# A change to a kernel

A Trainium2 kernel in raw Bass. Each change is traced through the code before it is run; then its result is given, and at the end why.

## The inputs

From the reference program:

~~~python
D_MODEL = 2048
BATCH = 1
SEQ = 256
DEPTH = 1
CHUNK = 64
EPS = 1e-6
M_HEADS = 4
M_DV = 256
M_DQK = 128
M_WIDTH = M_HEADS * M_DV
M_QK_WIDTH = M_HEADS * M_DQK
C_WIDTH = 1024
C_GROUPS = 8
C_KERNEL = 3
D_FF = 5504
F_KERNEL = 3
SPLIT_SIZES = (M_QK_WIDTH, M_QK_WIDTH, M_WIDTH, M_WIDTH, M_HEADS, M_HEADS,
               C_WIDTH, C_WIDTH, C_WIDTH, D_MODEL, D_MODEL)
IN_WIDTH = sum(SPLIT_SIZES)
F_GATE_OFFSET = 2 * M_QK_WIDTH + 2 * M_WIDTH + M_HEADS
DEPTH_2 = 2
N_MIXERS = 2
NORM_EPS = 1e-6
GLA_HEADS = 4
GLA_QK = D_MODEL // 2
GLA_V = D_MODEL
GLA_DK = GLA_QK // GLA_HEADS
GLA_DV = GLA_V // GLA_HEADS
GLA_GATE_RANK = 16
GLA_GATE_TAU = 16.0
GLA_CHUNK = 64
GLA_IN = 2 * GLA_QK + 2 * GLA_V + GLA_GATE_RANK
MLA_HEADS = 16
MLA_Q_RANK = 512
MLA_KV_RANK = 512
MLA_NOPE = 128
MLA_ROPE = 64
MLA_V = 128
MLA_WIDTH = MLA_HEADS * MLA_V
MLA_IN = MLA_Q_RANK + MLA_KV_RANK + MLA_ROPE + MLA_WIDTH
ROPE_THETA = 10000.0
Q_BLOCK = 128
_drawn_inputs = setup_inputs
def setup_inputs(seed=0):
    out = dict(first_inputs(seed))
    for name, value in second_inputs(seed + 1).items():
        if name != "x":
            out[name + "_2"] = value
    return out
def setup_inputs(seed=0):
    import zlib
    import numpy as np
    out = dict(_drawn_inputs(seed))
    spreads = {}
    factors = {'mlstm_head_g': 4.639, 'norm_ffn_g': 2.7, 'ffn_conv_b': 2.699}
    for name, (base, spread) in spreads.items():
        noise = np.random.default_rng([zlib.crc32(name.encode()), seed]).standard_normal(out[name].shape)
        drawn = base * np.exp(spread * noise) if base else spread * noise
        out[name] = __import__('jax').numpy.asarray(drawn.astype(out[name].dtype))
    for name, factor in factors.items():
        out[name] = (out[name] * factor).astype(out[name].dtype)
    return out
~~~

## The kernel

This version passes the check below. Parts that the changes do not touch are left out, as marked.

~~~python
from contextlib import ExitStack
import concourse.bass as bass
from concourse import mybir
P = 128
T = 256
D = 2048
KT = D // P
CHUNK = 64
PI = 3.14159265358979
PI_INSIDE = 3.1415925
EPS = 1e-6
M_HEADS, M_DV, M_DQK = 4, 256, 128
C_TILES = 1024 // P
D_FF = 5504
F_TILES = D_FF // P
G_HEADS, G_DK, G_DV, G_RANK, G_TAU = 4, 256, 512, 16, 16.0
A_HEADS, A_RANK, A_NOPE, A_ROPE, A_V = 16, 512, 128, 64, 128
A_TILES = A_RANK // P
HALF = A_ROPE // 2
UNIT = 1024
RING = 4
PHASES = [
# ... lines 23 to 36 left out
N_CHUNKS = sum(n * units for _, n, units, *_ in PHASES) // 2
PARAMS = [
# ... lines 39 to 43 left out
N_PARAMS = sum(n for _, n in PARAMS)
def program(nc, x_in, stream_in, params_in, v_bias_in, gk2_in, positions_in, out):
    fp32, fp32r, i32 = mybir.dt.float32, mybir.dt.float32r, mybir.dt.int32
    ALU = mybir.AluOpType
    ACT = mybir.ActivationFunctionType
    AX = mybir.AxisListType.X
# ... lines 50 to 53 left out
    def count(which, name, i, j):
        start, per = base[name]
        k = start[which] + j
        return k if i is None else i * per[which] + k
    def unit_of(name, i, j):
        start, per = base[name]
        k = start[0] + j
        if i is None:
            return k, k % RING, k // RING
        assert per[0] % RING == 0
        return i * per[0] + k, k % RING, i * (per[0] // RING) + k // RING
    ctx = ExitStack()
    with ctx:
        def sb(name, shape, dt=fp32):
            return ctx.enter_context(nc.sbuf_tensor(name, shape, dt))
        def sem(name):
            return ctx.enter_context(nc.semaphore(name))
# ... lines 71 to 74 left out
        n_hi = sb("n_hi", [P, KT, T], fp32r)
        n_lo = sb("n_lo", [P, KT, T], fp32r)
        par = sb("par", [P, N_PARAMS])
        normed = sb("normed", [P, 4, T])
# ... lines 79 to 91 left out
            def __init__(self, at):
                self.at = at
            def place(self, name, shape, dt=fp32):
                n = 4
                for s in shape[1:]:
                    n *= s
                t = nc.alloc_sbuf_tensor_at(name, shape, dt, offset=self.at)
                self.at += -(-n // 32) * 32
                assert self.at <= arena_end, (name, self.at - arena_end)
                return t
# ... lines 102 to 203 left out
        mo_hi = a.place("mo_hi", [P, KT, T], fp32r)
        mo_lo = a.place("mo_lo", [P, KT, T], fp32r)
# ... lines 206 to 217 left out
        a_out = a.place("a_out", [P, 4, T])
        row_max = a.place("row_max", [P, 2, 2])
        neg_max = a.place("neg_max", [P, 2, 2])
        row_sum = a.place("row_sum", [P, 2, 2])
        row_inv = a.place("row_inv", [P, 2, 2])
        a = Arena(y2_at)
        latent = a.place("latent", [P, 2 * A_TILES, T])
# ... lines 225 to 232 left out
        logits = a.place("logits", [P, 2, 3 * P])
        probs = a.place("probs", [P, 2, 3 * P])
        a = Arena(arena_start + 4 * 2 * C_TILES * T)
        pos_i = a.place("pos_i", [P, T], i32)
# ... lines 237 to 241 left out
        def pcols(name):
            at = 0
            for n, k in PARAMS:
                if n == name:
                    return par[:, at:at + k]
                at += k
# ... lines 248 to 252 left out
        def gains(name):
            return pcols(name).rearrange("p (i m) -> p i m", m=2)
        def fours(columns):
            return columns.rearrange("p (g m) -> p g m", m=4)
        def pb(name):
            return ctx.enter_context(nc.psum_tensor(name, [P, 512], fp32))
# ... lines 259 to 262 left out
        x_loaded = [sem(f"x_loaded{g}") for g in range(KT // 4)]
        gains_ready = sem("gains_ready")
        squares_ready = sem("squares_ready")
        bias_loaded = sem("bias_loaded")
        pos_loaded = sem("pos_loaded")
        gk2_loaded = sem("gk2_loaded")
        raw_ready = [sem("raw_ready0"), sem("raw_ready1")]
        hi_ready = sem("hi_ready")
        lo_ready = sem("lo_ready")
        unit_done = sem("unit_done")
        acc_taken = [sem("acc_taken0"), sem("acc_taken1")]
        tok_taken = sem("tok_taken")
        const_ready = sem("const_ready")
        sq_ready = sem("sq_ready")
        sq_added = sem("sq_added")
        stat_ready = sem("stat_ready")
        std_ready = sem("std_ready")
        rstd_ready = sem("rstd_ready")
        normed_ready = sem("normed_ready")
        nhi_ready = sem("nhi_ready")
        act_ready = sem("act_ready")
        scaled_ready = sem("scaled_ready")
        x_normed = sem("x_normed")
        mean_ready = sem("mean_ready")
        x_added = sem("x_added")
        x_added_pool = sem("x_added_pool")
        stored = sem("stored")
        dve_step = sem("dve_step")
        act_step = sem("act_step")
        pool_step = sem("pool_step")
        rows_ready = sem("rows_ready")
        rows_t_ready = sem("rows_t_ready")
        row_pre = sem("row_pre")
        row_log = sem("row_log")
        a_col_ready = sem("a_col_ready")
        bcast_ready = sem("bcast_ready")
        bcast_taken = sem("bcast_taken")
        decay_masked = sem("decay_masked")
        scores_ready = sem("scores_ready")
        st_ready = sem("st_ready")
        pv_ready = sem("pv_ready")
        den_ready = sem("den_ready")
        h_ready = sem("h_ready")
# ... lines 306 to 326 left out
        gk_taken = sem("gk_taken")
        glog_ready = sem("glog_ready")
        gcum_ready = sem("gcum_ready")
        restart_ready = sem("restart_ready")
        rank_ones = sem("rank_ones")
# ... lines 332 to 334 left out
        decays_ready = sem("decays_ready")
# ... lines 336 to 360 left out
        inv_ready = sem("inv_ready")
        probs_ready = sem("probs_ready")
# ... lines 363 to 366 left out
        mohi_ready = sem("mohi_ready")
        molo_ready = sem("molo_ready")
        block = ctx.enter_context(nc.Block())
        def taken(eng, b, name, i, j):
            eng.wait_ge(acc_taken[b], count(1 + b, name, i, j + 1))
        class Chain:
            def __init__(self, eng, steps):
                self.eng, self.steps, self.n = eng, steps, 0
                self.i, self.per, self.start = None, 0, 0
            def loop(self, i, per):
                self.i, self.per, self.start = i, per, self.n
            def done(self, iterations):
                assert self.n - self.start == self.per, (self.n - self.start, self.per)
                self.n = self.start + iterations * self.per
                self.i = None
            def step(self, ins):
                ins.then_inc(self.steps, 1)
                self.n += 1
            def wait(self):
                self.eng.wait_ge(self.steps, self.n if self.i is None else self.i * self.per + self.n)
            def link(self, ins):
                self.step(ins)
                self.wait()
        NORM = {n: k for k, n in enumerate(["mix", "ffn", "out", "pre0", "post0", "pre1", "post1"])}
        STAT = {n: k for k, n in enumerate(["mix", "ffn", "out", "post0", "pre1", "post1"])}
        POOLED = {n: k for k, n in enumerate(["ffn", "out", "post0", "post1"])}
        TO_ACT = {n: k for k, n in enumerate(["mix", "ffn", "pre0", "pre1"])}
# ... lines 394 to 413 left out
        def _(pe):
            def unit(name, i, j):
                u, s, _ = unit_of(name, i, j)
                pe.wait_ge(lo_ready, u + 1)
                return s
            def bank(b, name, i, j):
                uses = count(1 + b, name, i, j)
                if i is not None or uses:
                    pe.wait_ge(acc_taken[b], uses)
                return acc[b]
            def tile(out, s, c, hi, lo, k, first, last):
                wc = slice(c * P, (c + 1) * P)
                nc.tensor.matmul(out, w_hi[:, s, wc], hi[:, k, :], start=first, stop=False)
                nc.tensor.matmul(out, w_hi[:, s, wc], lo[:, k, :], start=False, stop=False)
                return nc.tensor.matmul(out, w_lo[:, s, wc], hi[:, k, :], start=False, stop=last)
            def feature_tile(name, i, j, b, use, hi, lo, wait_act=None, ready=None):
                o = bank(b, name, i, use)[:, 0:T]
                for n in range(2):
                    s = unit(name, i, j + n)
                    for c in range(8):
                        if wait_act is not None and c % 4 == 0:
                            pe.wait_ge(act_ready, wait_act * KT + 8 * n + c + 4)
                        if ready is not None and c % 4 == 0:
                            pe.wait_ge(ready[0], (8 * n + c + 4) // ready[1])
                        last = tile(o, s, c, hi, lo, 8 * n + c, n + c == 0, 8 * n + c == KT - 1)
                    last.then_inc(unit_done, 1)
            def token_tiles(name, i, j, units, per_unit, width, hi, lo, k0=0):
                n_k = units * per_unit
                uses = count(3, name, i, 0)
                if i is not None or uses:
                    pe.wait_ge(tok_taken, 2 * uses)
                for n in range(units):
                    s = unit(name, i, j + n)
                    for c in range(per_unit):
                        k = n * per_unit + c
                        wc = slice(c * width, (c + 1) * width)
                        for t in range(2):
                            tt = slice(t * P, (t + 1) * P)
                            o = tok[t][:, 0:width]
                            nc.tensor.matmul(o, hi[:, k0 + k, tt], w_hi[:, s, wc], start=k == 0, stop=False)
                            nc.tensor.matmul(o, hi[:, k0 + k, tt], w_lo[:, s, wc], start=False, stop=False)
                            last = nc.tensor.matmul(o, lo[:, k0 + k, tt], w_hi[:, s, wc], start=False,
                                                    stop=k == n_k - 1)
                    last.then_inc(unit_done, 1)
            def norm_sum(n):
                pe.wait_ge(sq_added, KT * (POOLED[n] + 1))
                nc.tensor.matmul(att[3][:, 0:T], ones[:, :], sumsq[:, :], start=True, stop=True)\
                    .then_inc(stat_ready, 1)
            def norm_sum_all(n):
                for k in range(KT):
                    if k % 4 == 0:
                        pe.wait_ge(squares_ready, (n == "pre1") * KT // 4 + k // 4 + 1)
                    last = nc.tensor.matmul(att[3][:, 0:T], ones[:, :], squares_all[:, k, :],
                                            start=k == 0, stop=k == KT - 1)
                last.then_inc(stat_ready, 1)
# ... lines 469 to 533 left out
            def up(i):
                for m in range(2):
                    feature_tile("wup", i, 2 * m, 1 - m, 0, n_hi, n_lo, wait_act=1)
# ... lines 537 to 562 left out
            with pe.Fori(0, G_HEADS) as i:
                for n in range(4):
                    feature_tile("gla", i, 2 * n, n % 2, n // 2, n_hi, n_lo)
                token_tiles("gla", i, 8, 8, 2, G_DV, n_hi, n_lo)
                pe.wait_ge(gk_taken, G_HEADS)
                pe.wait_ge(qx_ready, 4 * i + 4)
                pe.wait_ge(kk_ready, 2 * i + 2)
# ... lines 570 to 608 left out
            def latent_sum(n):
                pe.wait_ge(lsq_added, A_TILES * (n + 1))
                if n:
                    pe.wait_ge(lstd_ready, 1)
                nc.tensor.matmul(att[3][:, 0:T], ones[:, :], l_sumsq[:, n, :], start=True, stop=True)\
                    .then_inc(lstat_ready, 1)
# ... lines 615 to 621 left out
            def pair_tile(i, j, b, use, k0):
                pe.wait_ge(c_ready, k0 + A_TILES)
                o = bank(b, "mla", i, use)
                s = unit("mla", i, j)
                for c in range(8):
                    m, k = divmod(c, A_TILES)
                    last = tile(o[:, m * T:(m + 1) * T], s, c, c_hi, c_lo, k0 + k, k == 0,
                                k == A_TILES - 1)
                return last
            def scores(i, n):
                pe.wait_ge(ptr_ready, 4 * i + max(n - 1, 0))
                for t, (at, width) in enumerate(((0, P), (P, T))):
                    tt = slice(t * P, (t + 1) * P)
                    o = att[n % 2][:, at:at + width]
                    nc.tensor.matmul(o, qn[:, n, tt], kn[:, n, 0:width], start=True, stop=False)
                    nc.tensor.matmul(o, q_rope[:, 0, tt], kr_m[:, 0, n, 0:width], start=False, stop=False)
                    last = nc.tensor.matmul(o, q_rope[:, 1, tt], kr_m[:, 1, n, 0:width],
                                            start=False, stop=True)
                last.then_inc(logits_ready, 1)
            def transposes(i, n):
                pe.wait_ge(probs_ready, 4 * i + n + 1)
                for b in range(3):
                    last = nc.tensor.transpose(att[n % 2][:, b * P:(b + 1) * P],
                                               probs[:, n % 2, b * P:(b + 1) * P], ident[:, :])
                last.then_inc(ptp_ready, 1)
            def outputs(i, n):
                pe.wait_ge(aout_ready, 4 * i + 2 * (n // 2))
                pe.wait_ge(ptr_ready, 4 * i + n + 1)
                o = att[2 + n % 2][:, 0:T]
                vv = slice(n * A_V, (n + 1) * A_V)
                nc.tensor.matmul(o, va[:, 0, vv], probs_t[:, n % 2, 0:T], start=True, stop=False)
                nc.tensor.matmul(o[:, P:T], va[:, 1, vv], probs_t[:, n % 2, T:3 * P], start=False, stop=True)\
                    .then_inc(apv_ready, 1)
# ... lines 655 to 688 left out
        def _(act):
            chain = Chain(act, act_step)
            def split(name, i, j):
                u, s, use = unit_of(name, i, j + RING)
                high(u, s, use)
            def high(u, s, use):
                if s % 2 == 0:
                    act.wait_ge(raw_ready[s // 2], 16 * use + 16)
                if not isinstance(u, int) or u >= RING:
                    act.wait_ge(unit_done, u - RING + 1)
                nc.scalar.activation(w_hi[:, s, :], raw[:, s, :], ACT.Copy).then_inc(hi_ready, 1)
            def unit_is_done(name, i, j):
                act.wait_ge(unit_done, unit_of(name, i, j)[0] + 1)
            def one_square(n, i, m, source, gain=None):
                act.wait_ge(sq_added, 2 * i + max(POOLED[n] * KT + m - 1, 0))
                ins = nc.scalar.activation(square[:, m, :], source, ACT.Square)
                if gain is not None:
                    ins = nc.scalar.activation(square_g[:, m, :], source, ACT.Square, scale=gain)
                ins.then_inc(sq_ready, 1)
            def norm_std(n):
                act.wait_ge(stat_ready, STAT[n] + 1)
                if NORM[n]:
                    act.wait_ge(rstd_ready, NORM[n])
                nc.scalar.activation(std[:, :], att[3][:, 0:T], ACT.Sqrt, bias=eps, scale=1.0 / D)\
                    .then_inc(std_ready, 1)
            def four_high(n, g):
                for m in range(4):
                    act.wait_ge(normed_ready, 4 * g + TO_ACT[n] * KT + m + 1)
                    nc.scalar.activation(n_hi[:, 4 * g + m, :], normed[:, m, :], ACT.Copy)\
                        .then_inc(nhi_ready, 1)
            def norm_high(n):
                with act.Fori(0, KT // 4) as g:
                    four_high(n, g)
            act.dma_start(par[:, :], params_in).then_inc(loaded, 16)
            act.dma_start(pos_i[:, :], positions_in.to_broadcast([P, T])).then_inc(pos_loaded, 16)
            act.dma_start(v_bias[:, :, :].rearrange("p h v -> p (h v)"),
                          v_bias_in.to_broadcast([P, M_HEADS * M_DV])).then_inc(bias_loaded, 16)
            eps = eps_col[:, :]
            for g in range(KT // 4):
# ... lines 728 to 822 left out
            def residual_squares(name, n, per, gain=None):
                with act.Fori(0, KT // 2) as i:
                    for j in range(per):
                        if j in (per // 2 - 1, per - 1):
                            m = 2 * j // per
                            taken(act, 1 - m, name, i, 0)
                            one_square(n, i, m, x[:, 2 * i + m, :],
                                       gains(gain)[:, i, m:m + 1] if gain else None)
                        split(name, i, j)
            residual_squares("wout", "ffn", 4)
            norm_std("ffn")
            norm_high("ffn")
            def up(i):
                for j in range(4):
                    if j in (1, 3):
                        n = j // 2
                        unit_is_done("wup", i, j)
                        if n == 0:
                            act.wait_ge(fsilu_ready, i)
                        else:
                            act.wait_ge(fact_ready, i)
                        nc.scalar.activation((f_gate, f_val)[n][:, :], acc[1 - n][:, 0:T], ACT.Identity,
# ... lines 845 to 854 left out
                    if j == 3:
                        act.wait_ge(fact_ready, i + 1)
                        nc.scalar.activation(f_hi[:, i, :], f_act[:, :], ACT.Copy)\
                            .then_inc(fhi_ready, 1)
            with act.Fori(0, F_TILES // 2) as pair:
                up(2 * pair)
                up(2 * pair + 1)
            up(F_TILES - 1)
            residual_squares("wdown", "out", 12, "g_out")
            norm_std("out")
            act.wait_ge(mean_ready, 1)
            nc.scalar.activation(std[:, :], mean_g[:, :], ACT.Sqrt, bias=eps, scale=1.0 / D)\
                .then_inc(std_ready, 1)
            norm_high("pre0")
            act.dma_start(gk2[:, :], gk2_in).then_inc(gk2_loaded, 16)
            act.wait_ge(rank_ones, 1)
            unit_is_done("rank", None, 1)
            nc.scalar.activation(rank_rows[0:G_RANK, :], acc[1][0:G_RANK, 0:T], ACT.Copy)\
                .then_inc(acc_taken[1], 1)
            split("rank", None, 0)
            split("rank", None, 1)
            for hd in range(G_HEADS):
                act.wait_ge(gk_ready, hd + 1)
                chain.step(nc.scalar.activation(g_log[:, hd, :], att[hd][:, :], ACT.Abs))
            chain.wait()
            for hd in range(G_HEADS):
                chain.step(nc.scalar.activation(g_log[:, hd, :], g_log[:, hd, :], ACT.Exp, scale=-1.0))
            chain.wait()
            for hd in range(G_HEADS):
                nc.scalar.activation(g_log[:, hd, :], g_log[:, hd, :], ACT.Ln, bias=1.0)\
                    .then_inc(glog_ready, 1)
            act.wait_ge(gcum_ready, G_HEADS)
            with act.Fori(0, G_HEADS) as i:
                for j in range(24):
                    if j == 0:
                        act.wait_ge(qx_ready, 4 * i)
                        act.wait_ge(kk_ready, 2 * i)
                        nc.scalar.activation(e_pos[:, :, :], gcum[:, i, :, :], ACT.Exp,
                                             scale=1.0 / G_TAU).then_inc(decays_ready, 1)
                        nc.scalar.activation(e_neg[:, :, :], gcum[:, i, :, :], ACT.Exp,
                                             scale=-1.0 / G_TAU).then_inc(decays_ready, 1)
                        act.wait_ge(to_end_ready, i + 1)
                        nc.scalar.activation(e_end[:, :, :], to_end[:, :, :], ACT.Exp,
                                             scale=1.0 / G_TAU).then_inc(decays_ready, 1)
                    if j in (5, 7):
                        n = (j - 5) // 2
                        unit_is_done("gla", i, j)
                        nc.scalar.activation(k_sb[:, n, :], acc[n][:, 0:T], ACT.Copy)\
                            .then_inc(acc_taken[n], 1)
                    if j == 18:
                        act.wait_ge(gpv_ready, i + 1)
                        act.wait_ge(og_ready, i)
                        for n in range(2):
                            nc.scalar.activation(o_sb[:, 2 * n:2 * n + 2, :], att[1 + n][:, :], ACT.Copy)\
                                .then_inc(osb_ready, 1)
                        for n in range(2):
                            nc.scalar.activation(o_sq[:, 2 * n:2 * n + 2, :], att[1 + n][:, :], ACT.Square)\
# ... lines 912 to 928 left out
            def mixer_output(name, n, to, flip, last_phase=False):
                def body(i, splits):
                    for j in range(4):
                        if j in (1, 3):
                            m = j // 2
                            unit_is_done(name, i, j)
                            b = 1 - m if flip else m
                            one_square(n, i, m, acc[b][:, 0:T])
                            nc.scalar.activation(to[:, 2 * i + m, :], acc[b][:, 0:T], ACT.Copy)\
                                .then_inc(acc_taken[b], 1)
                        if splits:
                            split(name, i, j)
# ... lines 941 to 953 left out
            def latent_std(n):
                act.wait_ge(lstat_ready, n + 1)
                nc.scalar.activation(l_std[:, n, :], att[3][:, 0:T], ACT.Sqrt, bias=eps,
                                     scale=1.0 / A_RANK).then_inc(lstd_ready, 1)
            def latent_high(n):
                for k in range(A_TILES * n, A_TILES * (n + 1)):
                    act.wait_ge(cnormed_ready, k + 1)
                    nc.scalar.activation(c_hi[:, k, :], normed[:, k % 4, :], ACT.Copy)\
                        .then_inc(chi_ready, 1)
# ... lines 963 to 985 left out
            with act.Fori(0, A_HEADS // 4) as i:
                for j in range(16):
# ... lines 988 to 997 left out
                    if j in (8, 12):
                        for n in range((j - 8) // 2, (j - 8) // 2 + 2):
                            act.wait_ge(neg_ready, 4 * i + n + 1)
                            for t, blocks in enumerate((slice(0, P), slice(P, 3 * P))):
                                nc.scalar.activation(probs[:, n % 2, blocks], logits[:, n % 2, blocks],
                                                     ACT.Exp, bias=neg_max[:, n % 2, t:t + 1],
                                                     accum_out=row_sum[:, n % 2, t:t + 1])\
# ... lines 1005 to 1018 left out
                    if j in (13, 15):
                        for n in range(j - 13, j - 11):
                            act.wait_ge(aout_ready, 4 * i + n + 1)
                            nc.scalar.activation(mo_hi[:, 4 * i + n, :], a_out[:, n, :], ACT.Copy)\
                                .then_inc(mohi_ready, 1)
                    split("mla", i, j)
            mixer_output("mlaout", "post1", y2, True, last_phase=True)
            norm_std("post1")
        @block.vector
        def _(dve):
            chain = Chain(dve, dve_step)
            def split(name, i, j):
                u, s, _ = unit_of(name, i, j + RING)
                rest(u, s)
            def rest(u, s):
                dve.wait_ge(hi_ready, u + 1)
                nc.vector.tensor_tensor(w_lo[:, s, :], raw[:, s, :], w_hi[:, s, :].bitcast(fp32),
                                        ALU.subtract).then_inc(lo_ready, 1)
            def unit_is_done(name, i, j):
                dve.wait_ge(unit_done, unit_of(name, i, j)[0] + 1)
            def norm_rstd(n):
                dve.wait_ge(std_ready, NORM[n] + 1)
                nc.vector.reciprocal(rstd[:, :], std[:, :]).then_inc(rstd_ready, 1)
                dve.wait_ge(rstd_ready, NORM[n] + 1)
            def four_normed(n, g, gain, scale):
                at = TO_ACT[n] * KT
                for m in range(4):
                    dve.wait_ge(act_ready, 4 * g + max(at + m - 3, 0))
                    nc.vector.scalar_tensor_tensor(
                        out=normed[:, m, :], in0=x[:, 4 * g + m, :], scalar=gain[:, g, m:m + 1],
                        in1=scale[:, :], op0=ALU.mult, op1=ALU.mult).then_inc(normed_ready, 1)
            def norm_tiles(n, gain, scale):
                with dve.Fori(0, KT // 4) as g:
                    four_normed(n, g, gain, scale)
            dve.wait_ge(loaded, 16)
            dve.wait_ge(pos_loaded, 16)
            chain.link(nc.vector.tensor_scalar(ang[:, :], pos_i[:, :], pcols("inv_freq"), None, ALU.mult))
            chain.link(nc.vector.tensor_scalar(turns_i[:, :], ang[:, :], 0.15915494309189535, None, ALU.mult))
            chain.link(nc.vector.tensor_copy(turns[:, :], turns_i[:, :]))
            source = ang[:, :]
            for part in (6.28125, 0.0019340515136718750, 1.2556659146e-06):
                chain.link(nc.vector.scalar_tensor_tensor(out=red[:, 0, :], in0=turns[:, :], scalar=-part,
                                                          in1=source, op0=ALU.mult, op1=ALU.add))
                source = red[:, 0, :]
            chain.link(nc.vector.tensor_scalar(red[:, 1, :], red[:, 0, :], 1.5707963267948966, None, ALU.add))
            for compare, edge, turn in ((ALU.is_gt, PI, -2 * PI), (ALU.is_lt, -PI, 2 * PI)):
                chain.link(nc.vector.tensor_scalar(wrap[:, :, :], red[:, :, :], edge, turn, compare, ALU.mult))
                chain.link(nc.vector.tensor_tensor(red[:, :, :], red[:, :, :], wrap[:, :, :], ALU.add))
            nc.vector.tensor_scalar(red[:, :, :], red[:, :, :], -PI_INSIDE, PI_INSIDE, ALU.max, ALU.min)\
                .then_inc(rope_red, 1)
            nc.vector.tensor_tensor(g_both[:, :], pcols("g_out"), pcols("g_pre0"), ALU.mult)\
                .then_inc(gains_ready, 1)
            norm_rstd("mix")
# ... lines 1072 to 1076 left out
            chain.link(nc.vector.tensor_tensor(logf[32:64, :], f_min[32:64, :], f_log[32:64, :],
                                               ALU.subtract))
            chain.link(nc.vector.tensor_copy(logf0[:, :], logf[32:32 + M_HEADS, :]))
            chain.link(nc.vector.memset(ones_row[:, :], 1.0))
            chain.link(nc.vector.tensor_tensor_scan(b_row[:, :], ones_row[:, :], logf0[:, :], 0.0,
                                                    ALU.mult, ALU.add))
            dve.wait_ge(row_pre, 1)
            chain.link(nc.vector.tensor_tensor(a_row[:, :], i_row[0:M_HEADS, :], b_row[:, :], ALU.subtract))
            chain.link(nc.vector.tensor_tensor_scan(mm_row[:, 0, :], a_row[:, :], a_row[:, :], 0.0,
                                                    ALU.max, ALU.max))
            nc.vector.tensor_tensor(mm_row[:, 1, :], mm_row[:, 0, :], b_row[:, :], ALU.add)\
                .then_inc(rows_ready, 1)
# ... lines 1089 to 1171 left out
            def residual(name, per):
                with dve.Fori(0, KT // 2) as i:
                    for j in range(per):
                        if j in (per // 2 - 1, per - 1):
                            m = 2 * j // per
                            unit_is_done(name, i, j)
                            nc.vector.tensor_tensor(x[:, 2 * i + m, :], acc[1 - m][:, 0:T],
                                                    x[:, 2 * i + m, :], ALU.add)\
                                .then_inc(acc_taken[1 - m], 1)
                        split(name, i, j)
# ... lines 1182 to 1232 left out
            for hd in range(G_HEADS):
# ... lines 1234 to 1238 left out
                nc.vector.tensor_tensor_scan(gcum[:, hd, :, :].rearrange("p a t -> p (a t)"),
                                             restart[:, :, :].rearrange("p a t -> p (a t)"),
                                             log_a[:, hd, :], 0.0, ALU.mult, ALU.add).then_inc(gcum_ready, 1)
            dve.wait_ge(gcum_ready, G_HEADS)
            dve.wait_ge(at_init, 2)
            with dve.Fori(0, G_HEADS) as i:
                chain.loop(i, 7)
                for j in range(24):
                    if j == 0:
                        dve.wait_ge(decays_ready, 3 * i)
                        b = gcum[:, i, :, :].rearrange("p a (c t) -> p (a c) t", t=CHUNK)
                        nc.vector.tensor_tensor(
                            to_end[:, :, :].rearrange("p a (c t) -> p (a c) t", t=CHUNK),
                            b[:, :, CHUNK - 1:CHUNK].to_broadcast([P, 2 * T // CHUNK, CHUNK]), b,
                            ALU.subtract).then_inc(to_end_ready, 1)
                    if j in (1, 3):
                        n = j // 2
# ... lines 1256 to 1290 left out
                    if j == 23:
# ... lines 1292 to 1295 left out
                        for v in range(4):
                            chain.step(nc.vector.scalar_tensor_tensor(
                                out=o_norm[:, v, :], in0=o_sb[:, v, :], scalar=pcols("g_gla")[:, v:v + 1],
                                in1=o_rstd[:, :], op0=ALU.mult, op1=ALU.mult))
# ... lines 1300 to 1304 left out
                    split("gla", i, j)
                chain.done(G_HEADS)
            def add_normed(n, gain, source, k):
                norm_rstd(n)
                half = k * KT // 2
                with dve.Fori(0, KT // 4) as g:
                    for m in range(4):
                        dve.wait_ge((x_added_pool, x_added)[m // 2], 2 * g + max(half + m % 2 - 1, 0))
                        nc.vector.scalar_tensor_tensor(
                            out=normed[:, m, :], in0=source[:, 4 * g + m, :],
                            scalar=fours(pcols(gain))[:, g, m:m + 1],
                            in1=rstd[:, :], op0=ALU.mult, op1=ALU.mult).then_inc(scaled_ready, 1)
                    for m in (2, 3):
                        dve.wait_ge(scaled_ready, 4 * g + (k * KT + m + 1))
                        nc.vector.tensor_tensor(x[:, 4 * g + m, :], x[:, 4 * g + m, :], normed[:, m, :],
                                                ALU.add).then_inc(x_added, 1)
            with dve.Fori(0, KT // 2) as i:
                for j in range(4):
                    split("glaout", i, j)
            dve.wait_ge(x_normed, KT)
            add_normed("post0", "g_post0", y, 0)
            norm_rstd("pre1")
            norm_tiles("pre1", fours(pcols("g_pre1")), rstd)
            def latent_normed(n):
                dve.wait_ge(lstd_ready, n + 1)
                chain.link(nc.vector.reciprocal(l_rstd[:, n, :], l_std[:, n, :]))
                for k in range(A_TILES * n, A_TILES * (n + 1)):
                    if k < 4:
                        dve.wait_ge(act_ready, 4 * KT)
                    else:
                        dve.wait_ge(c_ready, k - 3)
                    nc.vector.scalar_tensor_tensor(
                        out=normed[:, k % 4, :], in0=latent[:, k, :],
                        scalar=pcols("g_latent")[:, k:k + 1], in1=l_rstd[:, n, :],
                        op0=ALU.mult, op1=ALU.mult).then_inc(cnormed_ready, 1)
            for j in range(16):
                split("latent", None, j)
                if j == 2 * A_TILES + 1:
                    latent_normed(0)
            for j in range(4):
                split("krope", None, j)
                if j == 1:
                    latent_normed(1)
            taken(dve, 0, "krope", None, 0)
            taken(dve, 1, "krope", None, 0)
            dve.wait_ge(rope_ready, 2)
            dve.wait_ge(krm_zero, 1)
            for n, (part, angle) in enumerate(((0, cosine), (1, sine), (1, cosine), (0, sine))):
                chain.step(nc.vector.tensor_tensor(rope_t[:, n, :], kr[:, part, :], angle[:, :], ALU.mult))
            chain.wait()
            for n in range(4):
                rows = slice(HALF * n, HALF * (n + 1))
                nc.vector.tensor_tensor(kr_m[rows, 0, n, :], rope_t[rows, 0, :], rope_t[rows, 1, :],
                                        ALU.subtract).then_inc(krm_ready, 1)
                nc.vector.tensor_tensor(kr_m[rows, 1, n, :], rope_t[rows, 2, :], rope_t[rows, 3, :],
                                        ALU.add).then_inc(krm_ready, 1)
            dve.wait_ge(krm_ready, 8)
            dve.wait_ge(causal_ready, 3)
            with dve.Fori(0, A_HEADS // 4) as i:
                chain.loop(i, 2 + 4 * 2)
                for j in range(16):
# ... lines 1366 to 1370 left out
                    if j == 5:
                        taken(dve, 0, "mla", i, 2)
                        chain.step(nc.vector.tensor_tensor(rope_t[:, 0, :], q_r[:, 0, :], cosine[:, :],
                                                           ALU.mult))
                        chain.step(nc.vector.tensor_tensor(rope_t[:, 1, :], q_r[:, 1, :], sine[:, :],
                                                           ALU.mult))
                        chain.wait()
                        nc.vector.tensor_tensor(q_rope[:, 0, :], rope_t[:, 0, :], rope_t[:, 1, :],
                                                ALU.subtract).then_inc(qrope_ready, 1)
                    if j == 7:
                        unit_is_done("mla", i, j)
                        for t in range(2):
                            nc.vector.tensor_copy(va[:, t, :], tok[t][:, :]).then_inc(tok_taken, 1)
                    if j in (8, 12):
                        first = (j - 8) // 2
                        for n in (first, first + 1):
                            dve.wait_ge(logits_ready, 4 * i + n + 1)
                            dve.wait_ge(exp_ready, 8 * i + max(2 * (n - 1), 0))
                            chain.link(nc.vector.scalar_tensor_tensor(
                                out=logits[:, n % 2, :], in0=att[n % 2][:, 0:3 * P],
# ... lines 1391 to 1397 left out
                        for n in (first, first + 1):
                            dve.wait_ge(exp_ready, 8 * i + 2 * n + 2)
                            nc.vector.reciprocal(row_inv[:, n % 2, :], row_sum[:, n % 2, :])\
                                .then_inc(inv_ready, 1)
                    if j in (12, 15):
                        for n in range(2 * (j // 15), 2 * (j // 15) + 2):
                            dve.wait_ge(apv_ready, 4 * i + n + 1)
                            taken(dve, 1 - n % 2, "mla", i, (2, 3, 3, 4)[n])
                            dve.wait_ge(molo_ready, 4 * i)
                            nc.vector.tensor_tensor(a_out[:, n, :], att[2 + n % 2][:, 0:T],
                                                    a_gate[:, n, :], ALU.mult).then_inc(aout_ready, 1)
                    split("mla", i, j)
# ... lines 1410 to 1414 left out
        @block.gpsimd
        def _(pool):
            chain = Chain(pool, pool_step)
            gp = nc.gpsimd
            def add_squares(n, with_gain=False):
                k = POOLED[n]
                pool.wait_ge(stat_ready, STAT[n])
                if with_gain:
                    chain.link(gp.memset(sumsq_g[:, :], 0.0))
                chain.link(gp.memset(sumsq[:, :], 0.0))
                with pool.Fori(0, KT // 2) as i:
                    for m in range(2):
                        pool.wait_ge(sq_ready, 2 * i + (k * KT + m + 1))
                        pool.wait_ge(sq_added, 2 * i + (k * KT + m))
                        ins = gp.tensor_tensor(sumsq[:, :], sumsq[:, :], square[:, m, :], ALU.add)
                        if with_gain:
                            ins = gp.tensor_tensor(sumsq_g[:, :], sumsq_g[:, :], square_g[:, m, :], ALU.add)
                        ins.then_inc(sq_added, 1)
            def norm_low(n):
                at = TO_ACT[n] * KT
                with pool.Fori(0, KT // 4) as g:
                    for m in range(4):
                        pool.wait_ge(nhi_ready, 4 * g + (at + m + 1))
                        gp.tensor_tensor(n_lo[:, 4 * g + m, :], normed[:, m, :],
                                         n_hi[:, 4 * g + m, :].bitcast(fp32), ALU.subtract)\
                            .then_inc(act_ready, 1)
            def add_scaled(k):
                with pool.Fori(0, KT // 4) as g:
                    for m in range(2):
                        pool.wait_ge(scaled_ready, 4 * g + (k * KT + m + 1))
                        gp.tensor_tensor(x[:, 4 * g + m, :], x[:, 4 * g + m, :], normed[:, m, :], ALU.add)\
                            .then_inc(x_added_pool, 1)
            gp.memset(eps_col[:, :], EPS).then_inc(const_ready, 1)
            chain.step(gp.memset(ident[:, :], 0.0))
            chain.step(gp.memset(head_row[:, :, :], 0.0))
            gp.memset(ones[:, :], 1.0).then_inc(const_ready, 1)
            chain.wait()
            gp.affine_select(out=ident[:, :], in_=ident[:, :], compare_op=ALU.not_equal, fill=1.0, base=0,
                             pattern=[[-1, P]], channel_multiplier=1).then_inc(const_ready, 1)
            gp.affine_select(out=head_row[:, :, :], in_=head_row[:, :, :], compare_op=ALU.not_equal, fill=1.0,
                             base=0, pattern=[[-1, M_HEADS], [0, P]], channel_multiplier=1)\
                .then_inc(const_ready, 1)
            norm_low("mix")
# ... lines 1458 to 1462 left out
            with pool.Fori(0, M_HEADS) as i:
# ... lines 1464 to 1466 left out
                gp.tensor_tensor(hm_lo[:, bass.ds(2 * i, 2), :], hm[:, :, :],
                                 hm_hi[:, bass.ds(2 * i, 2), :].bitcast(fp32), ALU.subtract)\
                    .then_inc(hmlo_ready, 1)
                for n in range(2):
                    pool.wait_ge(ychi_ready, 2 * i + n + 1)
                    gp.tensor_tensor(yc_lo[:, 2 * i + n, :], cz[:, :],
                                     yc_hi[:, 2 * i + n, :].bitcast(fp32), ALU.subtract)\
                        .then_inc(yclo_ready, 1)
            with pool.Fori(0, KT // 2) as i:
                for m in range(2):
# ... lines 1477 to 1482 left out
                    gp.tensor_tensor(mg_lo[:, 2 * i + m, :], merged[:, :],
                                     mg_hi[:, 2 * i + m, :].bitcast(fp32), ALU.subtract)\
                        .then_inc(mglo_ready, 1)
            add_squares("ffn")
            norm_low("ffn")
            with pool.Fori(0, F_TILES) as i:
                pool.wait_ge(fhi_ready, i + 1)
                gp.tensor_tensor(f_lo[:, i, :], f_act[:, :], f_hi[:, i, :].bitcast(fp32), ALU.subtract)\
                    .then_inc(flo_ready, 1)
            add_squares("out", with_gain=True)
            norm_low("pre0")
            gp.memset(rank_rows[:, :], 1.0).then_inc(rank_ones, 1)
            chain.step(gp.memset(restart[:, :, :], 1.0))
            chain.step(gp.memset(kept[:, :], 1.0))
            gp.memset(a_t[:, :, :], 0.0).then_inc(at_init, 1)
            chain.wait()
            gp.affine_select(out=kept[:, :], in_=kept[:, :], compare_op=ALU.is_ge, fill=0.0, base=0,
                             pattern=[[1, P]], channel_multiplier=-1).then_inc(at_init, 1)
            gp.memset(restart[:, :, :].rearrange("p a (c t) -> p (a c) t", t=CHUNK)[:, :, 0:1], 0.0)\
                .then_inc(restart_ready, 1)
            with pool.Fori(0, G_HEADS) as i:
                taken(pool, 0, "gla", i, 1)
                taken(pool, 1, "gla", i, 1)
# ... lines 1506 to 1514 left out
                gp.tensor_tensor(og_lo[:, bass.ds(4 * i, 4), :], o_norm[:, :, :],
                                 og_hi[:, bass.ds(4 * i, 4), :].bitcast(fp32), ALU.subtract)\
                    .then_inc(oglo_ready, 1)
                chain.done(G_HEADS)
            add_squares("post0")
            pool.wait_ge(x_normed, KT)
            add_scaled(0)
            norm_low("pre1")
            def latent_low(n):
                for k in range(A_TILES * n, A_TILES * (n + 1)):
                    pool.wait_ge(chi_ready, k + 1)
                    gp.tensor_tensor(c_lo[:, k, :], normed[:, k % 4, :], c_hi[:, k, :].bitcast(fp32),
                                     ALU.subtract).then_inc(c_ready, 1)
            chain.link(gp.memset(l_sumsq[:, :, :], 0.0))
            chain.step(gp.memset(causal[:, :], 0.0))
            gp.memset(kr_m[:, :, :, :], 0.0).then_inc(krm_zero, 1)
            chain.wait()
# ... lines 1532 to 1534 left out
                                 pattern=[[-1, P]], channel_multiplier=1).then_inc(causal_ready, 1)
            gp.memset(row_max[:, :, :], 0.0).then_inc(causal_ready, 1)
            for k in range(2 * A_TILES):
                taken(pool, k % 2, "latent", None, k // 2)
                if k:
                    pool.wait_ge(lsq_added, k)
                n = k // A_TILES
                gp.tensor_tensor(l_sumsq[:, n, :], l_sumsq[:, n, :], l_square[:, k % 2, :], ALU.add)\
                    .then_inc(lsq_added, 1)
                if k == A_TILES + 1:
                    latent_low(0)
            latent_low(1)
            pool.wait_ge(krm_ready, 8)
            with pool.Fori(0, A_HEADS // 4) as i:
                chain.loop(i, 2 + 4)
                taken(pool, 0, "mla", i, 2)
                chain.step(gp.tensor_tensor(rope_t[:, 2, :], q_r[:, 1, :], cosine[:, :], ALU.mult))
                chain.step(gp.tensor_tensor(rope_t[:, 3, :], q_r[:, 0, :], sine[:, :], ALU.mult))
                chain.wait()
                gp.tensor_tensor(q_rope[:, 1, :], rope_t[:, 2, :], rope_t[:, 3, :], ALU.add)\
                    .then_inc(qrope_ready, 1)
                for pair in range(2):
                    for n in (2 * pair, 2 * pair + 1):
                        pool.wait_ge(inv_ready, 4 * i + n + 1)
                        chain.step(gp.tensor_tensor(
                            probs[:, n % 2, 0:P], probs[:, n % 2, 0:P],
                            row_inv[:, n % 2, 0:1].to_broadcast([P, P]), ALU.mult))
                        gp.tensor_tensor(
                            probs[:, n % 2, P:3 * P], probs[:, n % 2, P:3 * P],
                            row_inv[:, n % 2, 1:2].to_broadcast([P, 2 * P]), ALU.mult)\
                            .then_inc(probs_ready, 1)
                    for n in (2 * pair, 2 * pair + 1):
                        pool.wait_ge(mohi_ready, 4 * i + n + 1)
                        gp.tensor_tensor(mo_lo[:, 4 * i + n, :], a_out[:, n, :],
                                         mo_hi[:, 4 * i + n, :].bitcast(fp32), ALU.subtract)\
                            .then_inc(molo_ready, 1)
                chain.done(A_HEADS // 4)
            add_squares("post1")
            add_scaled(1)
def kernel(**inputs):
    import concourse.bacc as _bacc
    import numpy as np
    from concourse.bass_utils import run_bass_kernel_spmd as _run
    arrays = lay_out({k: np.asarray(v) for k, v in inputs.items()})
    nc = _bacc.Bacc("TRN2", target_bir_lowering=False, num_devices=1)
    ins = {n: nc.dram_tensor(n, v.shape, mybir.dt.from_np(v.dtype), kind="ExternalInput").ap()
           for n, v in arrays.items()}
    out = nc.dram_tensor("out", (P, KT, T), mybir.dt.float32, kind="ExternalOutput").ap()
    program(nc, out=out, **ins)
    got = _run(nc, [arrays], core_ids=[0]).results[0]["out"]
    return np.ascontiguousarray(got.transpose(2, 1, 0).reshape(1, T, D))
def lay_out(a):
    import numpy as np
    splits = (M_HEADS * M_DQK, M_HEADS * M_DQK, M_HEADS * M_DV, M_HEADS * M_DV, M_HEADS, M_HEADS,
              C_TILES * P, C_TILES * P, C_TILES * P, D, D)
    offs = [sum(splits[:n]) for n in range(len(splits))]
    cols = {n: slice(o, o + w) for n, o, w in zip("q k v o i f cb cc ch gm gc".split(), offs, splits)}
# ... lines 1592 to 1594 left out
    at = [0, 0]
    def put(w, width=P):
        k, n = w.shape
        for c in range(0, n, width):
            for r in range(0, k, P):
                block = w[r:r + P, c:c + width]
                chunks[at[0], 0:block.shape[0], at[1]:at[1] + block.shape[1]] = block
                at[1] += width
                if at[1] == 2 * UNIT:
                    at[0], at[1] = at[0] + 1, 0
    def end():
        if at[1]:
            at[0], at[1] = at[0] + 1, 0
    def tile_of(w, m):
        return w[:, m * P:(m + 1) * P]
# ... lines 1610 to 1666 left out
    def col(v):
        return v.reshape(-1, P).T
# ... lines 1669 to 1681 left out
    params = {
# ... lines 1683 to 1688 left out
        "inv_freq": np.tile(freq.astype(np.float32), 4)[:, None],
# ... lines 1690 to 1701 left out
~~~

## The check

Each version is built for the chip and then run in the instruction-level simulator with its race detector on. The run must end, and the outputs must be finite and agree with the reference within bounds. A version can fail by a data race, a semaphore race, a deadlock, NaN or inf, wrong values, a read of memory that it has not written, or a refusal by the build. The simulator fills memory that was never written with NaN and refuses most reads of bytes that still belong to an earlier tile.

## Change 1, to the kernel above

~~~diff
--- before.py
+++ after.py
@@ -281,6 +281,7 @@
         normed_ready = sem("normed_ready")
         nhi_ready = sem("nhi_ready")
         act_ready = sem("act_ready")
+        act_ready_dve = sem("act_ready_dve")
         scaled_ready = sem("scaled_ready")
         x_normed = sem("x_normed")
         mean_ready = sem("mean_ready")
@@ -432,7 +433,9 @@
                     s = unit(name, i, j + n)
                     for c in range(8):
                         if wait_act is not None and c % 4 == 0:
-                            pe.wait_ge(act_ready, wait_act * KT + 8 * n + c + 4)
+                            four = wait_act * KT // 4 + 2 * n + c // 4 + 1
+                            pe.wait_ge(act_ready, 3 * four)
+                            pe.wait_ge(act_ready_dve, four)
                         if ready is not None and c % 4 == 0:
                             pe.wait_ge(ready[0], (8 * n + c + 4) // ready[1])
                         last = tile(o, s, c, hi, lo, 8 * n + c, n + c == 0, 8 * n + c == KT - 1)
@@ -883,10 +886,10 @@
             for hd in range(G_HEADS):
                 nc.scalar.activation(g_log[:, hd, :], g_log[:, hd, :], ACT.Ln, bias=1.0)\
                     .then_inc(glog_ready, 1)
-            act.wait_ge(gcum_ready, G_HEADS)
             with act.Fori(0, G_HEADS) as i:
                 for j in range(24):
                     if j == 0:
+                        act.wait_ge(gcum_ready, G_HEADS)
                         act.wait_ge(qx_ready, 4 * i)
                         act.wait_ge(kk_ready, 2 * i)
                         nc.scalar.activation(e_pos[:, :, :], gcum[:, i, :, :], ACT.Exp,
@@ -1041,12 +1044,18 @@
                 nc.vector.reciprocal(rstd[:, :], std[:, :]).then_inc(rstd_ready, 1)
                 dve.wait_ge(rstd_ready, NORM[n] + 1)
             def four_normed(n, g, gain, scale):
-                at = TO_ACT[n] * KT
+                at = TO_ACT[n] * KT // 4
                 for m in range(4):
-                    dve.wait_ge(act_ready, 4 * g + max(at + m - 3, 0))
+                    if m == 0:
+                        dve.wait_ge(act_ready_dve, g + at)
+                    else:
+                        dve.wait_ge(act_ready, 3 * g + max(3 * at + m - 3, 0))
                     nc.vector.scalar_tensor_tensor(
                         out=normed[:, m, :], in0=x[:, 4 * g + m, :], scalar=gain[:, g, m:m + 1],
                         in1=scale[:, :], op0=ALU.mult, op1=ALU.mult).then_inc(normed_ready, 1)
+                dve.wait_ge(nhi_ready, 4 * (g + at) + 1)
+                nc.vector.tensor_tensor(n_lo[:, 4 * g, :], normed[:, 0, :], n_hi[:, 4 * g, :].bitcast(fp32),
+                                        ALU.subtract).then_inc(act_ready_dve, 1)
             def norm_tiles(n, gain, scale):
                 with dve.Fori(0, KT // 4) as g:
                     four_normed(n, g, gain, scale)
@@ -1330,7 +1339,8 @@
                 chain.link(nc.vector.reciprocal(l_rstd[:, n, :], l_std[:, n, :]))
                 for k in range(A_TILES * n, A_TILES * (n + 1)):
                     if k < 4:
-                        dve.wait_ge(act_ready, 4 * KT)
+                        dve.wait_ge(act_ready, 3 * KT)
+                        dve.wait_ge(act_ready_dve, KT)
                     else:
                         dve.wait_ge(c_ready, k - 3)
                     nc.vector.scalar_tensor_tensor(
@@ -1433,7 +1443,7 @@
             def norm_low(n):
                 at = TO_ACT[n] * KT
                 with pool.Fori(0, KT // 4) as g:
-                    for m in range(4):
+                    for m in (1, 2, 3):
                         pool.wait_ge(nhi_ready, 4 * g + (at + m + 1))
                         gp.tensor_tensor(n_lo[:, 4 * g + m, :], normed[:, m, :],
                                          n_hi[:, 4 * g + m, :].bitcast(fp32), ALU.subtract)\
@@ -1553,21 +1563,20 @@
                 chain.wait()
                 gp.tensor_tensor(q_rope[:, 1, :], rope_t[:, 2, :], rope_t[:, 3, :], ALU.add)\
                     .then_inc(qrope_ready, 1)
-                for pair in range(2):
-                    for n in (2 * pair, 2 * pair + 1):
-                        pool.wait_ge(inv_ready, 4 * i + n + 1)
-                        chain.step(gp.tensor_tensor(
-                            probs[:, n % 2, 0:P], probs[:, n % 2, 0:P],
-                            row_inv[:, n % 2, 0:1].to_broadcast([P, P]), ALU.mult))
-                        gp.tensor_tensor(
-                            probs[:, n % 2, P:3 * P], probs[:, n % 2, P:3 * P],
-                            row_inv[:, n % 2, 1:2].to_broadcast([P, 2 * P]), ALU.mult)\
-                            .then_inc(probs_ready, 1)
-                    for n in (2 * pair, 2 * pair + 1):
-                        pool.wait_ge(mohi_ready, 4 * i + n + 1)
-                        gp.tensor_tensor(mo_lo[:, 4 * i + n, :], a_out[:, n, :],
-                                         mo_hi[:, 4 * i + n, :].bitcast(fp32), ALU.subtract)\
-                            .then_inc(molo_ready, 1)
+                for n in range(4):
+                    pool.wait_ge(inv_ready, 4 * i + n + 1)
+                    chain.step(gp.tensor_tensor(
+                        probs[:, n % 2, 0:P], probs[:, n % 2, 0:P],
+                        row_inv[:, n % 2, 0:1].to_broadcast([P, P]), ALU.mult))
+                    gp.tensor_tensor(
+                        probs[:, n % 2, P:3 * P], probs[:, n % 2, P:3 * P],
+                        row_inv[:, n % 2, 1:2].to_broadcast([P, 2 * P]), ALU.mult)\
+                        .then_inc(probs_ready, 1)
+                for n in range(4):
+                    pool.wait_ge(mohi_ready, 4 * i + n + 1)
+                    gp.tensor_tensor(mo_lo[:, 4 * i + n, :], a_out[:, n, :],
+                                     mo_hi[:, 4 * i + n, :].bitcast(fp32), ALU.subtract)\
+                        .then_inc(molo_ready, 1)
                 chain.done(A_HEADS // 4)
             add_squares("post1")
             add_scaled(1)
~~~

### Trace

**Step 1. The hunks.**
- `act_ready_dve`: one new semaphore.
- `feature_tile`: the single wait on `act_ready` becomes `act_ready >= 3 * four` plus `act_ready_dve >= four`.
- ACT: `act.wait_ge(gcum_ready, G_HEADS)` moves into the `gla` loop at `j == 0`.
- `four_normed`: new wait numbers, then a VectorE subtract that writes `n_lo[:, 4 * g, :]` from `normed[:, 0, :]` and `n_hi`.
- `latent_normed`: waits `act_ready >= 3 * KT` and `act_ready_dve >= KT`.
- `norm_low`: GpSimd now takes m = 1, 2, 3 only.
- GpSimd attention body: four `probs` scalings first, then four `mo_lo` subtractions, instead of two and two twice.

**Step 2. Semaphore totals.** `TO_ACT` holds four norms: mix 0, ffn 1, pre0 2, pre1 3. Per norm GpSimd now increments `act_ready` 4 x 3 = 12 times and VectorE increments `act_ready_dve` 4 times. After four norms the values are 48 and 16. `latent_normed` asks for 3 * 16 = 48 and 16, exactly the totals. Each semaphore has one incrementing engine. Closed.

**Step 3. Does the matmul wait cover each tile it reads?** With `wait_act=1`, n=0, c=0: `four = 4 + 0 + 0 + 1 = 5`, so `act_ready >= 15` and `act_ready_dve >= 5`. That is all of mix (12 and 4) plus ffn group 0 (3 and 1), which covers tiles 0 to 3. At n=1, c=4: `four = 4 + 2 + 1 + 1 = 8`, values 24 and 8, which covers tiles 12 to 15. With `wait_act=3` the last is `four = 16`, values 48 and 16, which are reached. Both writers of `n_lo` are covered, and `n_hi` is covered through their own `nhi_ready` waits. Closed.

**Step 4. Can a `normed` slot be overwritten too early?** Slot 0 has two readers, ACT in `four_high` and now the VectorE subtract. Group g, m=0 waits `act_ready_dve >= g + at`. For ffn `at = 4`: at g=1 the wait is 5, the increment of the group 0 subtract, and that subtract waited for the ACT copy.

For m=1, ffn, g=1: `3 + max(12 + 1 - 3, 0) = 13`, which is 12 of mix plus the m=1 tile of group 0. For m=3 it is 15, the m=3 tile. For g=3, m=2: `9 + 11 = 20`. Group 2's m=2 tile is number 12 + 6 + 2 = 20. These are exact.

For mix, `at = 0`: `max(m - 3, 0) = 0` gives `3 * g`, so g=1 waits for 3, all of group 0. That is stricter than needed. Group 0's tiles are all already issued, so it can be met. Closed.

**Step 5. Operands of the new subtract.** It reads `normed[:, 0, :]`, written by VectorE four instructions earlier. The Trainium skill's VectorE page warns that a same-engine read after write is not made safe by the DRAIN. Here `dve.wait_ge(nhi_ready, 4 * (g + at) + 1)` stands between. ACT increments it after waiting `normed_ready >= 4 * g + TO_ACT[n] * KT + 1`, so completion of the producer is implied.

The target is right: pre1, g=2 gives 4 * (2 + 12) + 1 = 57, and ACT's number for tile 8 of norm 3 is 48 + 8 + 1 = 57. The `n_hi` read is ordered by the same wait. Both SBUF inputs start at partition 0, the output is SBUF, and `bitcast(fp32)` beside an fp32r output has the form GpSimd had. Index expressions such as `4 * (g + at)` are products of a compound expression; `up(2 * pair + 1)` already forms `i * per[0] + k`. Closed.

**Step 6. Could VectorE overwrite `n_lo` while TensorE still reads the former norm's values?** `n_lo[:, 4g]` formerly came from GpSimd. VectorE enters `norm_tiles` after `norm_rstd`, which waits on `std_ready`. That comes from ACT's `norm_std`, after the squares of the preceding phase, whose TensorE work follows the users of `n_lo` in program order, and the skill has matmuls completing in order. In addition, the subtract follows ACT's write of the same `n_hi` tile, which needs the same ordering. Closed.

**Step 7. Can the new wait on ACT cycle?** VectorE issues all four `normed` tiles of the group before waiting for the first ACT copy. ACT's `four_high` needs only `normed_ready`. GpSimd's tiles need `nhi_ready`, numbers 2 to 4 of the group, which ACT gives without VectorE's subtract. In ffn and pre0 `norm_high` stands right after the standard deviations, with no split between. The mix code on ACT and VectorE is partly left out, so the exact interleaving there is not shown. ACT's first `RING` units in `high` do not wait on `unit_done`.

**Step 8. `norm_low` with m in (1, 2, 3).** The wait `4 * g + (at + m + 1)` still uses `at = TO_ACT[n] * KT`; m=1, g=0, mix waits 2, and tile 1's copy is the second. The tiles {0, 4, 8, 12} come from VectorE and the other twelve from GpSimd, so all 16 are written once. Closed.

**Step 9. `normed` in other phases.** In `add_normed` the first writes for post0 follow `norm_rstd("post0")`, long after TensorE waited for all pre0 tiles. At pre1, m=0 waits `act_ready_dve >= 12`, already true, so it does not guard against GpSimd's `add_scaled(0)` read of slot 0. Is anything else in between? `norm_rstd("pre1")` needs `norm_sum_all`, which waits for all squares through `squares_ready`. The squares are taken of the updated x; the ACT lines are left out. The former wait, `max(48 - 3, 0) = 45`, was likewise about the earlier norms' total and guarded nothing here, so this order rests on unchanged waits.

**Step 10. The `gcum_ready` wait.** It is repeated four times at the constant 4, before the first read of `gcum`. The semaphore only rises. `glog_ready` increments are issued before it. Closed.

**Step 11. GpSimd attention order: a deadlock?** GpSimd now needs `inv_ready` 4i+3 and 4i+4 before `mo_lo` 0 and 1. VectorE gives these at j=12, ahead of `a_out` 0 and 1. Its chain there is `logits_ready` 4i+3, from `scores(i, 2)`, which waits `ptr_ready >= 4i + 1`. That follows the transposes, hence `probs_ready` 4i+1, which GpSimd gives first. The printed wait on `molo_ready` in the loop is `4 * i`, only the former iteration's total. ACT's `mo_hi` needs `aout_ready`, not `molo_ready`. No cycle appears.

**Step 12. Same order: a race?** `a_out` has four separate slots, and the next iteration's writes wait `molo_ready >= 4 * i`, which counts all four reads. `probs[:, 0]` for n=2 is touched only after `inv_ready` 4i+3, after ACT's exponentials. `mo_lo` tiles remain distinct. Steps per iteration are 2 + 4 = 6, matching `chain.loop(i, 2 + 4)`. Closed.

**Step 13. Weighing.** No printed line leads to a fault. The riskiest new access is VectorE's read of `normed[:, 0, :]` and `n_hi[:, 4 * g, :]`, closed by `dve.wait_ge(nhi_ready, 4 * (g + at) + 1)`. The remaining risk is an unseen line that still counts `act_ready` by 16 per norm, which would hang. The forecast is a pass.

Verdict before the run: it passes the check (chance of passing: 88 in 100).

### Result

The version passed the check.

## Why change 1 passed

A near version failed with a data race:

~~~text
RaceCondition: Single-core race (core 0)
WRITE(e_pos_118) without proper synchronization with prior op READ(g_log_116) which is DVE instruction #978, but this WRITE is only synchronized with DVE instructions through #977.
Prior Instruction I-7069 : DVE TensorScalarPtr wait:S[glog_ready]>=2 out=[dt.float32@log_a_132_set+512:[[2048, 128], [1, 512]]] in=[dt.float32@att1_set:[[512, 128], [1, 512]], 0, dt.float32@g_log_116_set+512:[[2048, 128], [1, 512]]] op0=AluOpType.min reverse0=False op1=AluOpType.subtract reverse1=False apply_transpose=False is_tensor_scalar_addr=False is_scalar_tensor_tensor=True is_tensor_tensor_scan=False negate_second_output=False  update:S[gk_taken]++1
[cut]
~~~

From that version to this one:

~~~diff
--- before.py
+++ after.py
@@ -890,5 +890,5 @@
                 for j in range(24):
                     if j == 0:
-                        act.wait_ge(gcum_ready, i + 1)
+                        act.wait_ge(gcum_ready, G_HEADS)
                         act.wait_ge(qx_ready, 4 * i)
                         act.wait_ge(kk_ready, 2 * i)
~~~

The move could most easily have broken the order between ACT's first write of `e_pos` and VectorE's reads of `g_log`. The code rule is that ACT must know VectorE's reads of the reused bytes complete before its first write of `e_pos`; here this is shown by `act.wait_ge(gcum_ready, G_HEADS)`. It was the last line before the loop. It is now the first statement at `j == 0` of trip 0, so nothing runs on ACT between the old place and the new one. Later trips find 4 already reached.

The near version waited `i + 1`, which is 1 in trip 0. One increment shows that the scan of head 0 is complete, and nothing that VectorE issued after it. The message names VectorE instruction #978 (I-7069), which waits `glog_ready` >= 2 and reads `g_log` at element offset 512, in rows of 2048 elements, while it writes `log_a`: this is head 1. ACT was ordered only through #977. `e_pos` evidently shares bytes with `g_log`; their placement is left out, so the message supplies this.

With 4, all four scans are complete. Each scan reads `log_a[:, hd, :]`, which the named instruction makes from `g_log`. The wait between that instruction and its scan is likely in the left-out lines of the `hd` loop.

On a chip. No chip run of this version is shown, and a pass in the simulator leaves that open.

The trace in hindsight. The forecast was right. Step 10 decided the hunk that the near version got wrong, but its reason is partial: it closes on "before the first read of `gcum`". For that read alone, `i + 1` would also have served in the near version. A count above 1 is needed in trip 0 because the write of `e_pos` lands on bytes that VectorE still reads as `g_log`; the trace never looks at that write. Step 13 ranks the read of `n_hi` first and leaves this write out. The result settles the doubt of step 7 about the interleaving in the mix code, that of step 13 about unseen counts of `act_ready`, and that of step 9 about slot 0 of `normed`. Steps 7 and 9 rested partly on left-out lines.

To carry over. When a wait moves into a loop or its count is loosened, check the first writes that follow it as well as the reads it seems to serve. In an arena with reused bytes, the full count may protect readers of another buffer.
